# A change to a kernel

A Trainium2 kernel in Tile for eight cores. Each change is traced through the code before it is run; then its result is given, and at the end why.

## The inputs

From the reference program:

~~~python
D_MODEL = 1024
BATCH = 1
SEQ = 512
DEPTH = 2
DEC_BATCH = 1
DEC_SEQ = 1024
PAST_LEN = 128
N_MIXERS = 2
N_A_LAYERS = (DEPTH + 1) // 2
N_B_LAYERS = DEPTH // 2
A_HEADS = 8
A_Q_LORA = 384
A_KV_LORA = 256
A_NOPE = 128
A_ROPE = 64
A_V = 128
A_WIDTH = A_HEADS * A_V
A_IN = A_Q_LORA + A_KV_LORA + A_ROPE + A_WIDTH
ROPE_THETA = 10000.0
Q_BLOCK = 128
B_WIDTH = 2 * D_MODEL
B_GROUPS = 8
B_GROUP_DIM = B_WIDTH // B_GROUPS
B_CHUNK = 128
B_IN = 3 * B_WIDTH
RMS_EPS = 1e-6
LN_EPS = 1e-5
kernel_name = "hybrid_mla_gmlp_encoder"
_first_inputs = setup_float32
_narrow_inputs = setup_float32
~~~

The reference program's inputs, by name, type and shape, before any split over the cores:

~~~text
x_prompt: bfloat16 [1, 512, 1024]
x_sample: bfloat16 [1, 1024, 1024]
norm_g: bfloat16 [2, 1024]
final_g: bfloat16 [1024]
a_w_in: bfloat16 [1, 1024, 1728]
a_q_norm: bfloat16 [1, 384]
a_kv_norm: bfloat16 [1, 256]
a_w_q_up: bfloat16 [1, 384, 1536]
a_w_kv_up: bfloat16 [1, 256, 2048]
a_w_out: bfloat16 [1, 1024, 1024]
b_w_in: bfloat16 [1, 1024, 6144]
b_ln_g: bfloat16 [1, 2048]
b_ln_b: bfloat16 [1, 2048]
b_w_s: bfloat16 [1, 8, 128, 128]
b_b_s: bfloat16 [1, 8, 128]
b_w_out: bfloat16 [1, 2048, 1024]
~~~

## The kernel

This version passes the check below. Parts that the changes do not touch are left out, as marked.

~~~python
import contextlib
import ml_dtypes
import numpy as np
import concourse.bass as bass
import concourse.tile as tile
from concourse import mybir
from concourse.libnrt import (
    TRN2_NUM_CORES_PER_NODE,
    PhysicalAddress,
    get_dma_mask_from_physical,
    logical_to_physical_core_id,
)
G8 = [list(range(8))]
F32 = mybir.dt.float32
BF = mybir.dt.bfloat16
HF = mybir.dt.float16
AF = mybir.ActivationFunctionType
OP = mybir.AluOpType
AX = mybir.AxisListType
D = 1024
SCALE = float((128 + 64) ** -0.5)
def input_shard_spec():
    c = ("core_a", "core_b", "hbm")
    return {
        "x_prompt": (None, c, None),
        "x_sample": (None, c, None),
        "a_w_q_up": (None, None, c),
        "a_w_kv_up": (None, None, c),
    }
def _tables():
    inv = 10000.0 ** (-np.arange(0, 64, 2, dtype=np.float32) / 64)
    ang = np.arange(1024, dtype=np.float32)[:, None] * inv[None, :].astype(np.float32)
    ang = np.concatenate([ang, ang], axis=-1)
    cos, sin = np.cos(ang).astype(np.float32), np.sin(ang).astype(np.float32)
    qtab = np.concatenate([cos.T, sin.T], axis=0)
    sgn = np.concatenate([-sin[:, :32], sin[:, 32:]], axis=1)
    ktab = np.concatenate([cos, sgn], axis=1)
    return np.ascontiguousarray(qtab), np.ascontiguousarray(ktab)
def kernel(tc, ins, outs):
    nc = tc.nc
    qtab_np, ktab_np = _tables()
    qtab_d = nc.inline_tensor((qtab_np * SCALE).astype(np.float16), name="qtab_const")
# ... lines 43 to 46 left out
    quad_d = nc.inline_tensor(np.tile(np.eye(32, dtype=np.float32), (4, 4)), name="quad_const")
    pair_d = nc.inline_tensor(np.tile(np.eye(64, dtype=np.float32), (2, 2)), name="pair_const")
    es = contextlib.ExitStack()
    with es, tc.manual_schedule():
# ... lines 51 to 54 left out
        pss = es.enter_context(tc.psum_pool(name="pss", bufs=2))
        flip = [0]
        def big():
            return psb.tile([128, 1024], F32, name="psbig", tag="big")
        def small(shape=(128, 512), dt=F32, tag=None):
            if tag is None:
                flip[0] ^= 1
                tag = "sa" if flip[0] else "sb"
            return pss.tile(list(shape), dt, name="ps" + tag, tag=tag)
        ev_s = cst.tile([128, 2, 8, 3, 128], HF, name="ev_s")
        ev_p = cst.tile([128, 8, 6, 64], HF, name="ev_p")
        oall_s = cst.tile([128, 8, 128], HF, name="oall_s")
        oall_p = cst.tile([128, 8, 64], HF, name="oall_p")
        vp_all = cst.tile([128, 8, 128], BF, name="vp_all")
        svp_all = cst.tile([128, 8, 2, 64], BF, name="svp_all")
        fin1 = cst.tile([128, 2, 8, 256], BF, name="fin1")
        fin2 = cst.tile([128, 8, 512], BF, name="fin2")
# ... lines 72 to 74 left out
        ones_h = cst.tile([128, 128], HF, name="ones_h")
        nc.vector.memset(ones_h[:], 1.0)
        wz = cst.tile([128, 512], HF, name="wz")
        nc.vector.memset(wz[:], 0.0)
        mhalf = cst.tile([128, 4], F32, name="mhalf")
        nc.vector.memset(mhalf[:], -0.5)
        invn = cst.tile([128, 1], F32, name="invn")
        nc.vector.memset(invn[0:64, :], 1.0 / 384)
        nc.vector.memset(invn[64:128, :], 1.0 / 256)
        eps = cst.tile([128, 1], F32, name="eps")
        nc.vector.memset(eps[:], 1e-6)
        warm = big()
        def warm_up(n):
            for i in range(n):
                nc.tensor.matmul(warm[:, 0:512], lhsT=ones_h[:], rhs=wz[:], start=True, stop=True)
        warm_up(9)
        X = cst.tile([128, 3, 512], BF, name="X")
# ... lines 92 to 95 left out
        pairm = cst.tile([128, 128], F32, name="pairm")
        nc.scalar.dma_start(out=pairm[:], in_=pair_d[:, :])
        sq0 = sml.tile([128, 1], F32, name="sq0", tag="gl", bufs=1)
        nc.scalar.activation(sq0[:], eps[:, 0:1], AF.Sqrt)
        aes = contextlib.ExitStack()
        apool = aes.enter_context(tc.sbuf_pool(name="apool", bufs=1))
        W = {}
        w_in = ins["a_w_in"][0].rearrange("(k p) c -> p k c", p=128)
        w_outA = ins["a_w_out"][0].rearrange("(k p) c -> p k c", p=128)
        w_inB = ins["b_w_in"][0].rearrange("(k p) c -> p k c", p=128)
        w_outB = ins["b_w_out"][0].rearrange("(k p) c -> p k c", p=128)
        srcs = []
        for j in range(2):
            srcs.append((("wl", j), w_in[:, 4 * j:4 * j + 4, 0:704], 4, 704))
        for j in range(2):
            srcs.append((("ga", j), w_in[:, :, 704 + 512 * j:704 + 512 * (j + 1)], 8, 512))
        for j in range(2):
            srcs.append((("oa", j), w_outA[:, 4 * j:4 * (j + 1), :], 4, 1024))
        for nm, off in (("v", 2048), ("u", 0), ("g", 4096)):
            for j in range(4):
# ... lines 116 to 119 left out
        def prefetch(n=1, after=None):
            for _ in range(n):
                s = next(it, None)
                if s is None:
                    return
                key, src, a, b = s
                t = ring.tile([128, 4096], BF, name="w_%s%d" % key, tag="ring")
                tv = t[:, 0:a * b].rearrange("p (a b) -> p a b", a=a)
                d = nc.sync.dma_start(out=tv, in_=src)
                if after is not None:
                    tc.add_manual_dep(d.ins, after.ins.name, mybir.DependencyInfo(mybir.DependencyClass.Sync, mybir.DependencyReason.DATA))
                W[key] = tv
        def cload(eng, name, shape, dt, src, pool=cst):
            t = pool.tile(list(shape), dt, name=name)
            eng.dma_start(out=t[:], in_=src)
            return t
        identb = cload(nc.gpsimd, "identb", [128, 128], BF, identb_d[:, :])
        gr1 = cload(nc.gpsimd, "gr1", [16, 128], BF, ins["norm_g"].rearrange("l (k p) -> (l k) p", p=128))
        prefetch(1)
        ident = cload(nc.gpsimd, "ident", [128, 128], HF, ident_d[:, :])
        for h in range(2):
            nc.sync.dma_start(out=X[h * 64:(h + 1) * 64, 2, :], in_=x_p[:, h * 512:(h + 1) * 512])
        prefetch(1)
        pid = nc.gpsimd.partition_id()
        ktab_s = cload(nc.gpsimd, "ktab_s", [128, 128], F32, ktab_s_d[bass.ds(pid, 1), :, :].rearrange("o p c -> (o p) c"))
        ktab_p = cst.tile([128, 128], F32, name="ktab_p")
        nc.gpsimd.dma_start(out=ktab_p[64:128, :], in_=ktab_p_d[bass.ds(pid, 1), :, :].rearrange("o p c -> (o p) c"))
        gr2 = cst.tile([64, 128], BF, name="gr2")
        lng, lnb = ins["b_ln_g"][0], ins["b_ln_b"][0]
        nc.sync.dma_start(out=gr2[0:3, :], in_=ins["a_q_norm"][0].rearrange("(k p) -> k p", p=128))
        nc.sync.dma_start(out=gr2[3:5, :], in_=ins["a_kv_norm"][0].rearrange("(k p) -> k p", p=128))
        nc.sync.dma_start(out=gr2[5:21, :], in_=lng.rearrange("(k p) -> k p", p=128))
        nc.sync.dma_start(out=gr2[21:37, :], in_=lnb.rearrange("(k p) -> k p", p=128))
        gd = lng.rearrange("(g d p) -> g d p", d=2, p=128)
        nc.gpsimd.dma_start(out=gr2[37:39, :], in_=gd[bass.ds(pid, 1)].rearrange("o d p -> (o d) p"))
        gd = lnb.rearrange("(g d p) -> g d p", d=2, p=128)
        nc.gpsimd.dma_start(out=gr2[39:41, :], in_=gd[bass.ds(pid, 1)].rearrange("o d p -> (o d) p"))
        wkv = cload(nc.sync, "wkv", [128, 2, 256], BF, ins["a_w_kv_up"][0].rearrange("(k p) c -> p k c", p=128), apool)
        wq = cload(nc.sync, "wq", [128, 3, 192], BF, ins["a_w_q_up"][0].rearrange("(k p) c -> p k c", p=128), apool)
        prefetch(1)
        qtab = apool.tile([128, 1024], HF, name="qtab")
        def junk():
            return sml.tile([128, 512], BF, name="junk", tag="junk", bufs=2)
        def rstd_of(ss_ap, out_p, inv, eps, name):
            n = out_p.shape[-1]
            t = sml.tile([128, 4], F32, name=name + "_ms", tag="ms")
            nc.vector.tensor_scalar(t[:, 0:n], ss_ap, inv, eps, op0=OP.mult, op1=OP.add)
            nc.gpsimd.tensor_tensor(out_p, t[:, 0:n], mhalf[:, 0:n], op=OP.pow)
        def sq(src, acc, on_act):
            if on_act:
                nc.scalar.activation(junk()[:], src, AF.Square, accum_out=acc)
            else:
                nc.vector.scalar_tensor_tensor(junk()[:], src, 1.0, src, op0=OP.mult, op1=OP.mult, accum_out=acc)
        def root(src, out_s, out_r, scale, bias):
            nc.scalar.activation(out_s, src, AF.Sqrt, scale=scale, bias=bias)
            nc.vector.reciprocal(out_r, out_s)
        def scale_0(i, src, r, on_act=False):
            h0 = sml.tile([128, 512], HF, name="h0", tag="h0", bufs=3)
            if on_act:
                nc.scalar.activation(h0[:], src, AF.Copy, scale=r)
            else:
                nc.vector.tensor_scalar(h0[:], src, r, None, op0=OP.mult)
            return h0
        def scale_1(i, h0, g8, hT, tag=None):
            pT = small((128, 1024), HF, tag=tag)
            for j in range(4):
                nc.tensor.transpose(pT[:, j * 128:(j + 1) * 128], h0[:, j * 128:(j + 1) * 128], ident[:])
            nc.vector.tensor_tensor(
                hT[:, :, i * 64:(i + 1) * 64].rearrange("c (h j) t -> c h j t", h=2),
                pT[:, 0:512].rearrange("c (j h t) -> c h j t", j=4, h=2),
                g8.rearrange("c (h j) -> c h j", h=2).unsqueeze(3).to_broadcast([128, 2, 4, 64]), op=OP.mult)
# ... lines 191 to 194 left out
        ) as cc:
            s_ak, s_aq, s_ap, s_os, s_op, s_vp, s_svp, *s_fin = cc.sems
            hT = sml.tile([128, 8, 192], HF, name="hT", tag="hT", bufs=1)
            ssA = sml.tile([128, 3], F32, name="ssA", tag="ssq")
            X1 = cst.tile([128, 8, 192], F32, name="X1")
            sqB = cst.tile([128, 8, 192], BF, name="sqB")
            hR = sqB[:].bitcast(HF)[:, :, 0:128]
            gm1 = cst.tile([128, 16], F32, name="gm1")
            rsA = sml.tile([128, 6], F32, name="rsA", tag="rsA", bufs=1)
            epsx = sml.tile([128, 2], F32, name="epsx", tag="epsx", bufs=1)
# ... lines 205 to 218 left out
            nc.tensor.matmul(ptA[:, 0:2], lhsT=pairm[:], rhs=ssA[:, 0:2], start=True, stop=True)
            root(ptA[:, 0:2], rsA[:, 0:2], rsA[:, 2:4], 1.0 / D, eps[:, 0:1])
            for i in range(2):
                p0 = slice(i * 64, (i + 1) * 64)
                nc.vector.tensor_scalar(epsx[p0, 0:1], ptA[p0, i:i + 1], 1e-6 / D, 1e-12, op0=OP.mult, op1=OP.add)
                nc.vector.tensor_copy(epsx[p0, 1:2], rsA[p0, 2 + i:3 + i])
            warm_up(6)
            hs = [scale_0(0, X[:, 0], rsA[:, 2:3]), scale_0(1, X[:, 1], rsA[:, 3:4], True), None]
            def wl(k, a, b):
                return W[("wl", k // 4)][:, k % 4, a:b]
            K1, K2 = big(), big()
            ps_kv, ps_q = K1[:, 0:512], K2[:, 0:512]
            def lat_kv(ks):
                for k in ks:
                    nc.tensor.matmul(ps_kv[:, 0:320], lhsT=hR[:, k, :], rhs=wl(k, 384, 704), start=k == 0, stop=k == 7)
            def lat_q(ks):
                for k in ks:
                    nc.tensor.matmul(ps_q[:, 0:384], lhsT=hR[:, k, :], rhs=wl(k, 0, 384), start=k == 0, stop=k == 7)
            sq(X[:, 2], ssA[:, 2:3], True)
            lat_kv(range(4))
            lat_q(range(4))
            ptP = small(tag="sb")
            nc.tensor.matmul(ptP[:, 0:1], lhsT=pairm[:], rhs=ssA[:, 2:3], start=True, stop=True)
            scale_1(0, hs[0], gm1[:, 0:8], hT, "sa")
            scale_1(1, hs[1], gm1[:, 0:8], hT, "sa")
            nc.scalar.activation(rsA[:, 4:5], ptP[:, 0:1], AF.Sqrt, scale=1.0 / D, bias=eps[:, 0:1])
            lat_kv(range(4, 8))
            lat_q(range(4, 8))
            def lat_pm(ks):
                for k in ks:
                    f, l = k == 0, k == 7
                    nc.tensor.matmul(ps_p[0:64, 0:384], lhsT=hT[:, k, 128:192], rhs=wl(k, 0, 384), start=f, stop=l)
                    nc.tensor.matmul(ps_p[64:128, 0:320], lhsT=hT[:, k, 128:192], rhs=wl(k, 384, 704), start=f, stop=l)
            send_s = apool.tile([128, 6, 128], HF, name="send_s")
            send_p = apool.tile([128, 6, 64], HF, name="send_p")
            lat_s = apool.tile([128, 768], HF, name="lat_s")
            lat_p = apool.tile([128, 384], HF, name="lat_p")
            ss = sml.tile([128, 3], F32, name="lss", tag="lss")
            lrs = sml.tile([128, 3], F32, name="lrs", tag="lrs")
            def rope_k(psrc, tab, dst, lo, hi, nm):
                t1 = sml.tile([128, 64], F32, name=nm + "t1", tag="rk1", bufs=2)
                t2 = sml.tile([128, 64], F32, name=nm + "t2", tag="rk2", bufs=2)
                nc.vector.tensor_tensor(t1[lo:hi, :], psrc, tab[lo:hi, 0:64], op=OP.mult)
                nc.vector.tensor_tensor(t2[lo:hi, 0:32], psrc[:, 32:64], tab[lo:hi, 64:96], op=OP.mult)
                nc.vector.tensor_tensor(t2[lo:hi, 32:64], psrc[:, 0:32], tab[lo:hi, 96:128], op=OP.mult)
                nc.vector.tensor_tensor(dst.rearrange("p (a c) -> p a c", a=2), t1[lo:hi, :].unsqueeze(1).to_broadcast([hi - lo, 2, 64]),
                                        t2[lo:hi, :].unsqueeze(1).to_broadcast([hi - lo, 2, 64]), op=OP.add)
            sgA = apool.tile([128, 8, 192], BF, name="sgA")
            gps = {}
            def gate_mm(f):
                if f % 2 == 0:
                    gps[f // 2] = small(tag="sa")
                ps, wt = gps[f // 2], W[("ga", f // 4)]
                a = f % 2
                for k in range(8):
                    nc.tensor.matmul(ps[:, a * 192:(a + 1) * 192], lhsT=wt[:, k, (f % 4) * 128:(f % 4 + 1) * 128],
                                     rhs=hT[:, k, :], start=k == 0, stop=k == 7)
            def gate_act(f2):
                th = sml.tile([128, 384], F32, name="thA", tag="th", bufs=2)
                nc.scalar.activation(th[:], gps[f2][:, 0:384], AF.Tanh, scale=0.5)
                gps[f2] = (gps[f2], th)
            def gate_dve(f2):
                ps, th = gps[f2]
                nc.vector.scalar_tensor_tensor(sgA[:, f2 * 2:f2 * 2 + 2, :].rearrange("p a t -> p (a t)"),
                                               th[:], 1.0, ps[:, 0:384], op0=OP.add, op1=OP.mult)
            def gate_ev(f2):
                gate_act(f2)
                gate_dve(f2)
            later = []
            def gate(f2):
                gate_mm(2 * f2)
                gate_mm(2 * f2 + 1)
                gate_act(f2)
                later.append(lambda: gate_dve(f2))
            ktab_r = apool.tile([128, 128], F32, name="ktab_r")
            nc.vector.tensor_scalar(ktab_r[:], ktab_s[:], epsx[:, 1:2], None, op0=OP.mult)
            nc.scalar.activation(junk()[:, 0:256], ps_kv[:, 0:256], AF.Square, accum_out=ss[:, 1:2])
            root(ss[:, 1:2], ss[:, 1:2], lrs[:, 1:2], 1.0 / 256, epsx[:, 0:1])
            nc.vector.tensor_scalar(lat_s[:, 384:640], ps_kv[:, 0:256], lrs[:, 1:2], None, op0=OP.mult)
            rope_k(ps_kv[:, 256:320], ktab_r, lat_s[:, 640:768], 0, 128, "rs")
            nc.scalar.activation(junk()[:, 0:384], ps_q[:, 0:384], AF.Square, accum_out=ss[:, 0:1])
            nc.scalar.activation(ss[:, 0:1], ss[:, 0:1], AF.Sqrt, scale=1.0 / 384, bias=epsx[:, 0:1])
            def sq_p():
                j2 = junk()
                nc.scalar.activation(j2[0:64, 0:384], ps_p[0:64, 0:384], AF.Square, accum_out=ss[0:64, 2:3])
                nc.scalar.activation(j2[64:128, 0:256], ps_p[64:128, 0:256], AF.Square, accum_out=ss[64:128, 2:3])
            def rstd_lp():
                root(ss[:, 2:3], ss[:, 2:3], lrs[:, 2:3], invn[:, 0:1], eps[:, 0:1])
            def send(q, ts, pL):
                for j, t in enumerate(ts):
                    nc.tensor.transpose(pL[:, j * 128:(j + 1) * 128], lat_s[:, t * 128:(t + 1) * 128], ident[:])
                nc.vector.tensor_copy(send_s[:, 3 * q:3 * q + 3, :], pL[:, 0:384].rearrange("c (t n) -> c t n", t=3))
                sem = (s_ak, s_aq)[q]
                i_as = cc.remote_dma_broadcast_einops(
                    ev_s[:, q].rearrange("p r t n -> p r (t n)"), send_s[:, 3 * q:3 * q + 3, :].rearrange("p t n -> p (t n)"), remote_sem=sem, repeat="R p f -> S p R f")
                cc.wait_inc(sem, i_as, acquire=[ev_s[:, q]])
            pg = small((128, 1024), BF, tag="sa")
            nc.tensor.transpose(pg[:, 0:41], gr2[0:41, :], identb[0:41, 0:41])
            nc.vector.reciprocal(rsA[:, 5:6], rsA[:, 4:5])
            hs[2] = scale_0(2, X[:, 2], rsA[:, 5:6])
            send(0, (3, 4, 5), small((128, 1024), HF, tag="sb"))
            dq = nc.sync.dma_start(out=qtab[:], in_=qtab_d[:, :])
            tc.add_manual_dep(dq.ins, cc.last_trigger.ins.name, mybir.DependencyInfo(mybir.DependencyClass.Sync, mybir.DependencyReason.DATA))
            nc.vector.reciprocal(lrs[:, 0:1], ss[:, 0:1])
            nc.vector.tensor_scalar(lat_s[:, 0:384], ps_q[:, 0:384], lrs[:, 0:1], None, op0=OP.mult)
            gm2 = cst.tile([128, 41], F32, name="gm2")
            nc.vector.tensor_copy(gm2[:], pg[:, 0:41])
            wqh = apool.tile([128, 3, 256], HF, name="wqh")
            wkvh = apool.tile([128, 2, 256], HF, name="wkvh")
            for k in range(2):
                nc.scalar.activation(wkvh[:, k, :], wkv[:, k, :], AF.Copy, scale=gm2[:, 3 + k:4 + k])
            for k in range(3):
                nc.scalar.activation(wqh[:, k, 0:192], wq[:, k, :], AF.Copy, scale=gm2[:, k:k + 1])
            scale_1(2, hs[2], gm1[:, 0:8], hT, "sa")
            send(1, (0, 1, 2), small((128, 1024), HF, tag="sb"))
            nc.vector.tensor_scalar(wqh[:, :, 192:224], wqh[:, :, 160:192], -1.0, None, op0=OP.mult)
            nc.vector.tensor_copy(wqh[:, :, 224:256], wqh[:, :, 128:160])
            ps_p = big()[:, 0:512]
            lat_pm(range(8))
            sq_p()
            gate_mm(0)
            rstd_lp()
            rope_k(ps_p[64:128, 256:320], ktab_p, lat_p[64:128, 256:384], 64, 128, "rp")
            gate_mm(1)
            nc.vector.tensor_scalar(lat_p[:, 0:256], ps_p[:, 0:256], lrs[:, 2:3], None, op0=OP.mult)
            nc.vector.tensor_scalar(lat_p[0:64, 256:384], ps_p[0:64, 256:384], lrs[0:64, 2:3], None, op0=OP.mult)
            QT = apool.tile([128, 1536], HF, name="QT")
            QR = apool.tile([128, 1536], HF, name="QR")
            KT = apool.tile([128, 1536], HF, name="KT")
            V = apool.tile([128, 12, 128], HF, name="V")
            def lat(t, c):
                if c < 2:
                    return ev_s[:, int(t < 3), 4 * c:4 * c + 4, t % 3, :]
                return ev_p[:, :, t, :]
            def r3(ap, c):
                return ap.rearrange("p (r n) -> p r n", r=4 if c < 2 else 8)
            def proj_k(c, tag="sa", dve=False):
                ck = small(tag=tag)
                for k in range(2):
                    nc.tensor.matmul(r3(ck[:], c), lhsT=wkvh[:, k, 0:128], rhs=lat(3 + k, c), start=k == 0, stop=k == 1)
                (nc.vector.tensor_copy if dve else nc.scalar.copy)(KT[:, c * 512:(c + 1) * 512], ck[:])
            def proj_q(c, tag="sa"):
                cq = small(tag=tag)
                for k in range(3):
                    nc.tensor.matmul(r3(cq[:], c), lhsT=wqh[:, k, 0:128], rhs=lat(k, c), start=k == 0, stop=k == 2)
                nc.scalar.activation(QT[:, c * 512:(c + 1) * 512], cq[:], AF.Copy, scale=SCALE)
            def proj_r(c, tag="sa"):
                cr = small(tag=tag)
                for k in range(3):
                    nc.tensor.matmul(r3(cr[:], c), lhsT=wqh[:, k, 128:256], rhs=lat(k, c), start=k == 0, stop=k == 2)
                tb = qtab[:, 512:1024] if c == 1 else qtab[:, 0:512]
                nc.vector.tensor_tensor(QR[:, c * 512:(c + 1) * 512], cr[:], tb, op=OP.mult)
            def proj_v(c, tag="sa", act=False):
                cv = small(tag=tag)
                for i in range(4):
                    for k in range(2):
                        if c < 2:
                            nc.tensor.matmul(cv[:, i * 128:(i + 1) * 128], lhsT=ev_s[:, 0, 4 * c + i, k, :], rhs=wkvh[:, k, 128:256], start=k == 0, stop=k == 1)
                        else:
                            for a in range(2):
                                nc.tensor.matmul(cv[a * 64:(a + 1) * 64, i * 128:(i + 1) * 128], lhsT=ev_p[:, 2 * i + a, 3 + k, :], rhs=wkvh[:, k, 128:256],
                                                 start=k == 0, stop=k == 1)
                (nc.scalar.copy if act else nc.vector.tensor_copy)(V[:, c * 4:(c + 1) * 4, :], cv[:].rearrange("p (i d) -> p i d", i=4))
            osend_s = apool.tile([128, 8, 128], HF, name="osend_s")
            osend_p = apool.tile([128, 8, 64], HF, name="osend_p")
            st8 = {}
            NU = 10
            def subs(u):
                if u < 8:
                    return [(u * 128, 0, 0, 8)]
                return [(1024 + ((u - 8) * 2 + i) * 128, 512 * i, 8, 4) for i in range(2)]
            def att_S(u):
                S = big()
                for q0, off, v0, nk in subs(u):
                    for i, c in enumerate((0, 1) if u < 8 else (2,)):
                        o = S[:, off + i * 512:off + (i + 1) * 512]
                        nc.tensor.matmul(o, lhsT=QT[:, q0:q0 + 128], rhs=KT[:, c * 512:(c + 1) * 512], start=True, stop=False)
                        nc.tensor.matmul(r3(o, c), lhsT=QR[:, q0:q0 + 128], rhs=lat(5, c), start=False, stop=True)
                n = len(subs(u))
                nm = sml.tile([128, 2], F32, name="nm", tag="nm")
                nc.vector.reduce_max(nm[:, 0:n], S[:].rearrange("p (a c) -> p a c", a=n), axis=AX.X, negate=True)
                Pt = apool.tile([128, 1024], HF, name="Pt", tag="Pt", bufs=3)
                l = sml.tile([128, 2], F32, name="l", tag="l")
                w = 1024 // n
                for i in range(n):
                    nc.scalar.activation(Pt[:, i * w:(i + 1) * w], S[:, i * w:(i + 1) * w], AF.Exp, bias=nm[:, i:i + 1], accum_out=l[:, i:i + 1])
                st8[u] = (Pt, l)
            def att_T(u):
                Pt, l = st8[u]
                n = len(subs(u))
                r = sml.tile([128, 2], F32, name="r", tag="r")
                nc.vector.reciprocal(r[:, 0:n], l[:, 0:n])
                dgs = []
                for i in range(n):
                    dg = sml.tile([128, 128], HF, name="dg", tag="dg", bufs=5)
                    nc.gpsimd.tensor_scalar(dg[:], ident[:], r[:, i:i + 1], 0.5, op0=OP.mult, op1=OP.mult)
                    dgs.append(dg)
                PT = apool.tile([128, 1024], HF, name="PT", tag="PT", bufs=3)
                tp = small((128, 1024), HF, tag="sa")
                for kt in range(8):
                    nc.tensor.transpose(tp[:, kt * 128:(kt + 1) * 128], Pt[:, kt * 128:(kt + 1) * 128], ident[:])
                nc.vector.tensor_copy(PT[:], tp[:])
                st8[u] = (PT, dgs)
            blk = {"n": 0, "dg": []}
            def att_rb(u):
                _, dgs = st8[u]
                blk["dg"] += dgs
                if len(blk["dg"]) == 4:
                    rb = small(tag="sb")
                    for i in range(4):
                        nc.tensor.matmul(rb[:, i * 128:(i + 1) * 128], lhsT=ones_h[:], rhs=blk["dg"][i][:], start=True, stop=True)
                    rbs = sml.tile([128, 512], F32, name="rbs", tag="rbs", bufs=1)
                    nc.scalar.copy(rbs[:], rb[:])
                    blk["rbs"] = rbs
                    blk["dg"] = []
            def att_PV(u):
                PT, dgs = st8[u]
                for q0, off, v0, nk in subs(u):
                    j = blk["n"] % 4
                    if j == 0:
                        blk["po"] = small(tag="sb")
                    po = blk["po"]
                    for kt in range(nk):
                        nc.tensor.matmul(po[:, j * 128:(j + 1) * 128], lhsT=V[:, v0 + kt, :], rhs=PT[:, off + kt * 128:off + (kt + 1) * 128], start=kt == 0, stop=kt == nk - 1)
                    if j == 3:
                        later.append(lambda c=blk["n"] // 4, po=po, rbs=blk["rbs"]: evac(c, po, rbs))
                    blk["n"] += 1
            def evac(c, po, rbs):
                if c < 2:
                    dst = osend_s[:, 4 * c:4 * c + 4, :].rearrange("p s n -> p (s n)")
                else:
                    dst = osend_p[:].rearrange("p s n -> p (s n)")
                nc.vector.tensor_tensor(dst, po[:], rbs[:], op=OP.mult)
                if c == 1:
                    i_os = cc.remote_dma_broadcast_einops(oall_s[:], osend_s[:], remote_sem=s_os, rearrange="R p S f -> S p R f")
                    cc.wait_inc(s_os, i_os, acquire=[oall_s[:]])
            def flush():
                for fn in later:
                    fn()
                later.clear()
            ogT = apool.tile([128, 8, 192], HF, name="ogT")
            proj_k(0, "sa")
            proj_k(1, "sb", True)
            pL2 = small((128, 1024), HF, tag="sb")
            for j in range(3):
                nc.tensor.transpose(pL2[:, j * 128:(j + 1) * 128], lat_p[:, j * 128:(j + 1) * 128], ident[:])
            nc.vector.tensor_copy(send_p[:].rearrange("c (h j) t -> c h j t", h=2), pL2[:, 0:384].rearrange("c (j h t) -> c h j t", j=3, h=2))
            i_ap = cc.remote_dma_broadcast_einops(
                ev_p[:].rearrange("p r t n -> p r (t n)"), send_p[:].rearrange("p t n -> p (t n)"), remote_sem=s_ap, repeat="R p f -> S p R f")
            t_ap = cc.last_trigger
            cc.wait_inc(s_ap, i_ap, acquire=[ev_p[:]])
            prefetch(1, t_ap)
            ws = cload(nc.sync, "ws", [128, 8, 128], BF, ins["b_w_s"][0].rearrange("g p q -> p g q"), apool)
# ... lines 472 to 476 left out
            fgt = cst.tile([128, 512], BF, name="fgt")
            for h in range(2):
                nc.sync.dma_start(out=fgt[h * 64:(h + 1) * 64, :], in_=ins["final_g"][h * 512:(h + 1) * 512].partition_broadcast(64))
            fgq = cst.tile([128, 256], BF, name="fgq")
# ... lines 481 to 483 left out
            wsT = cst.tile([128, 8, 128], BF, name="wsT")
            wsr = cst.tile([128, 2, 128], BF, name="wsr")
            bsh = cst.tile([128, 8, 128], BF, name="bsh")
            bsho = cst.tile([128, 128], F32, name="bsho")
            bias_s = cst.tile([128, 16, 128], HF, name="bias_s")
            bias_o = cst.tile([128, 2, 128], F32, name="bias_o")
            wdup = cst.tile([128, 2, 2, 64], BF, name="wdup")
# ... lines 491 to 493 left out
            nc.gpsimd.tensor_scalar(bsh[:], bs_raw[:], 0.5, 1.0, op0=OP.mult, op1=OP.mult)
            def prep_1(_):
                pW = small((128, 1024), BF, tag="sb")
                for g in range(8):
                    nc.tensor.transpose(pW[:, g * 128:(g + 1) * 128], ws[:, g, :], identb[:])
                nc.scalar.activation(wsT[:].rearrange("p g q -> p (g q)"), pW[:], AF.Copy, scale=0.5)
            def prep_2(_):
                pW2 = small((128, 1024), BF, tag="sb")
                for qh in range(2):
                    nc.tensor.transpose(pW2[:, qh * 128:(qh + 1) * 128], wdup[:, qh].rearrange("p d c -> p (d c)"), identb[:])
                nc.scalar.activation(wsr[:].rearrange("p a b -> p (a b)"), pW2[:, 0:256], AF.Copy, scale=0.5)
            fill = {0: [(prep_1, 0)], 1: [(prep_2, 0), (proj_k, 2)], 2: [(gate, 2)], 3: [(proj_q, 2)], 4: [(proj_r, 2)],
                    5: [(lambda c: proj_v(c, act=True), 2)]}
            proj_v(0, "sa", True)
            proj_v(1, "sb")
            nc.scalar.activation(sq0[:], eps[:, 0:1], AF.Tanh)
            gate_act(0)
            proj_r(0, "sb")
            proj_q(0, "sa")
            gate_dve(0)
            proj_r(1, "sb")
            att_S(0)
            proj_q(1, "sa")
            att_S(1)
            gate(1)
# ... lines 519 to 527 left out
            def res(a):
                pp[a] = big()[:, 0:512] if a < 2 else small(tag="sb")[:]
                for h in ((a,) if a < 2 else (0, 1)):
                    for c in range(4):
                        for i in ((0, 1) if a < 2 else (2,)):
                            o = c * 128 + i * 64 if a < 2 else (h * 4 + c) * 64
                            nc.tensor.matmul(pp[a][:, o:o + 64], lhsT=X[:, i, c * 128:(c + 1) * 128], rhs=identb[:, h * 64:(h + 1) * 64], start=o == 0, stop=False)
# ... lines 535 to 550 left out
            i_op = cc.remote_dma_broadcast_einops(oall_p[:], osend_p[:], remote_sem=s_op, rearrange="R p S f -> S p R f")
            cc.wait_inc(s_op, i_op, acquire=[oall_p[:]])
            prefetch(2)
            gl = sml.tile([128, 1], F32, name="gl", tag="gl", bufs=1)
            nc.scalar.activation(gl[:], eps[:, 0:1], AF.Sqrt)
            hT2 = cst.tile([128, 8, 192], HF, name="hT2")
            rbc = cst.tile([128, 192], F32, name="rbc")
            TK = {0: (0, 128), 1: (128, 192)}
# ... lines 559 to 561 left out
                def mm(f, k):
                    o = (f % 4) * 128 if a < 2 else f * 64
                    nc.tensor.matmul(pp[a][:, o:o + n], lhsT=W[("oa", k // 4)][:, k % 4, f * 128:(f + 1) * 128], rhs=ogT[:, k, t0:t0 + n],
                                     start=False, stop=k == 7 and f % (last + 1) == last)
# ... lines 566 to 573 left out
            def statB(p):
                t0, t1 = TK[p]
                for f in range(8):
                    nc.tensor.matmul(B4[:, t0:t1], lhsT=ones_h[:], rhs=sqB[:, f, t0:t1], start=f == 0, stop=f == 7)
                nc.scalar.activation(rbc[:, t0:t1], B4[:, t0:t1], AF.Sqrt, scale=1.0 / D, bias=eps[:, 0:1])
                nc.vector.reciprocal(rbc[:, t0:t1], rbc[:, t0:t1])
                for f in range(8):
                    nc.vector.scalar_tensor_tensor(hT2[:, f, t0:t1], X1[:, f, t0:t1], gm1[:, 8 + f:9 + f], rbc[:, t0:t1], op0=OP.mult, op1=OP.mult)
# ... lines 582 to 603 left out
            vs = bpool.tile([128, 2048], BF, name="vs")
            vp = bpool.tile([128, 8, 128], BF, name="vp")
            uT = bpool.tile([128, 16, 192], BF, name="uT")
            svT = bpool.tile([128, 16, 128], BF, name="svT")
            svp_send = bpool.tile([128, 2, 8, 64], BF, name="svp_send")
            sT = bpool.tile([128, 16, 192], BF, name="sT")
            X1b = bpool.tile([128, 8, 192], BF, name="X1b")
            nc.gpsimd.tensor_copy(X1b[:], X1[:])
            def v_s(j, ps=None, mid=None):
                wt = W[("v", j)]
                ps = small() if ps is None else ps
                for k in range(8):
                    if k == 4 and mid is not None:
                        mid()
                    nc.tensor.matmul(ps[:, 0:512], lhsT=hT2[:, k, 0:128], rhs=wt[:, k, :], start=k == 0, stop=k == 7)
                if j == 0:
                    nc.scalar.activation(gl[:], eps[:, 0:1], AF.Gelu)
                nc.scalar.activation(vs[:, j * 512:(j + 1) * 512], ps[:, 0:512], AF.Gelu)
            def v_p(j):
                wv = W[("v", j)].rearrange("p k (s h d) -> p k s h d", s=2, h=2)
                ps = small()
                for k in range(8):
                    for h in range(2):
                        nc.tensor.matmul(ps[h * 64:(h + 1) * 64, 0:256].rearrange("p (s d) -> p s d", s=2), lhsT=hT2[:, k, 128:192], rhs=wv[:, k, :, h, :],
                                         start=k == 0, stop=k == 7)
                nc.scalar.activation(vp[:, 2 * j:2 * j + 2, :].rearrange("p s d -> p (s d)"), ps[:, 0:256], AF.Gelu)
# ... lines 630 to 642 left out
            stp = sml.tile([128, 2, 6], F32, name="stp", tag="stp")
            for j in range(2):
                nc.vector.bn_stats(stp[:, j, :], vp[:, 4 * j:4 * j + 4, :].rearrange("p s d -> p (s d)"))
            mvp = sml.tile([128, 2], F32, name="mvp", tag="mvp")
            nc.vector.bn_aggr(mvp[:], stp[:])
            m2 = sml.tile([128, 1], F32, name="m2", tag="m2")
            nc.vector.tensor_tensor(m2[:], mvp[:, 0:1], mvp[:, 0:1], op=OP.mult)
            nc.vector.tensor_tensor(mvp[:, 1:2], mvp[:, 1:2], m2[:], op=OP.add)
            rv = sml.tile([128, 2], F32, name="rv", tag="rv")
            def send_vp():
                pm = small()
                nc.tensor.matmul(pm[:, 0:2], lhsT=pairm[:], rhs=mvp[:], start=True, stop=True)
                mvq = sml.tile([128, 2], F32, name="mvq", tag="mvq")
                nc.vector.tensor_scalar(mvq[:], pm[:, 0:2], 0.5, None, op0=OP.mult)
                m3 = sml.tile([128, 1], F32, name="m3", tag="m3")
# ... lines 658 to 662 left out
                i_vp = cc.remote_dma_broadcast_einops(vp_all[:], vp[:], remote_sem=s_vp, rearrange="R p S f -> S p R f")
                cc.wait_inc(s_vp, i_vp, acquire=[vp_all[:]])
                t_vp.append(cc.last_trigger)
            t_vp = []
            v_s(3, None, send_vp)
            prefetch(2, t_vp[0])
            st = sml.tile([128, 4, 6], F32, name="st", tag="st")
            for j in range(4):
                nc.vector.bn_stats(st[:, j, :], vs[:, j * 512:(j + 1) * 512])
            mv = sml.tile([128, 2], F32, name="mv", tag="mv")
# ... lines 673 to 675 left out
            def feat_tiles(key, j, cb, mid=None):
                wt = W[(key, j)]
                for a2 in range(2):
                    ps = small()
                    for a in range(2):
                        f = a2 * 2 + a
                        for k in range(8):
                            nc.tensor.matmul(ps[:, a * 192:(a + 1) * 192], lhsT=wt[:, k, f * 128:(f + 1) * 128], rhs=hT2[:, k, :],
                                             start=k == 0, stop=k == 7)
                    cb(j * 4 + a2 * 2, ps)
                    if mid is not None:
                        mid(a2)
            def u_cb(f, ps):
                nc.scalar.activation(uT[:, f:f + 2, :].rearrange("p a t -> p (a t)"), ps[:, 0:384], AF.Gelu)
            def mix_s(f4):
                pv = small()
                for a in range(4):
                    f = f4 * 4 + a
                    nc.tensor.matmul(pv[:, a * 128:(a + 1) * 128], lhsT=vs[:, f * 128:(f + 1) * 128], rhs=wsT[:, f // 2, :], start=True, stop=True)
                for a in range(4):
                    f = f4 * 4 + a
                    nc.vector.scalar_tensor_tensor(svT[:, f, :], pv[:, a * 128:(a + 1) * 128], gm2[:, 5 + f:6 + f], bias_s[:, f, :], op0=OP.mult, op1=OP.add)
            def mix_p(h):
                pv = small()
                for c in range(4):
                    for qh in range(2):
                        nc.tensor.matmul(pv[:, c * 128:(c + 1) * 128], lhsT=vp_all[h * 64:(h + 1) * 64, 2 * c + qh, :], rhs=wsr[h * 64:(h + 1) * 64, qh, :],
                                         start=qh == 0, stop=qh == 1)
                nc.vector.scalar_tensor_tensor(svp_send[:, h].rearrange("p (c a) n -> p c (a n)", c=4), pv[:].rearrange("p (c n) -> p c n", c=4),
                                               gm2[:, 37 + h:38 + h], bias_o[:, h, :].unsqueeze(1).to_broadcast([128, 4, 128]), op0=OP.mult, op1=OP.add)
# ... lines 706 to 709 left out
            i_svp = cc.remote_dma_broadcast_einops(svp_all[:], svp_send[:], remote_sem=s_svp, rearrange="R p t S f -> S p R t f")
            cc.wait_inc(s_svp, i_svp, acquire=[svp_all[:]])
            prefetch(2, cc.last_trigger)
            feat_tiles("u", 2, u_cb, lambda a2: mix_s(a2))
# ... lines 714 to 717 left out
            def g_cb(f, ps):
                th = sml.tile([128, 384], F32, name="thB", tag="th", bufs=2)
                nc.scalar.activation(th[:], ps[:, 0:384], AF.Tanh, scale=0.5)
                sg = sml.tile([128, 384], BF, name="sgB", tag="sgB", bufs=2)
                nc.vector.scalar_tensor_tensor(sg[:], th[:], 1.0, ps[:, 0:384], op0=OP.add, op1=OP.mult)
                if f == 0:
                    nc.vector.tensor_tensor(uT[:, :, 128:192], uT[:, :, 128:192], svp_all[:].rearrange("p r t n -> p (r t) n"), op=OP.mult)
                nc.vector.tensor_tensor(sT[:, f:f + 2, :].rearrange("p a t -> p (a t)"), sg[:], uT[:, f:f + 2, :].rearrange("p a t -> p (a t)"), op=OP.mult)
# ... lines 726 to 729 left out
            fss = sml.tile([128, 4], F32, name="fss", tag="fss", bufs=1)
            PC = [(128, 64, 0), (0, 64, 0), (64, 32, 2), (96, 32, 3)]
            def store(i):
                t0, nt, a = PC[i]
                with tc.If(pid_sp == 0):
                    if i == 0:
                        o = outs[0][0].rearrange("(r t) (q c) -> q t r c", t=64, q=2)
                    else:
                        o = outs[1][0].rearrange("(r a t) (q c) -> a q t r c", a=128 // nt, t=nt, q=128 // nt)[a]
                    for q in range(128 // nt):
                        nc.sync.dma_start(out=o[q], in_=fin[i][q * nt:(q + 1) * nt])
# ... lines 741 to 754 left out
            def fin_b(i, ps):
                nt = PC[i][1]
                w = nt * 8
                yg = bpool.tile([128, 512], BF, name="yg", tag="yg", bufs=2)
                rs = sml.tile([128, 3], F32, name="frs", tag="rs")
# ... lines 760 to 765 left out
                for arm in tc.SwitchCoreId([mybir.EngineType.Pool], n=4 * TRN2_NUM_CORES_PER_NODE):
                    rank = arm.logical % 8
                    base = arm.logical - rank
                    def phys(r):
                        return logical_to_physical_core_id(base + r, arm.node_id_4, trn_type="TRN2")
# ... lines 771 to 774 left out
                    else:
                        n = sum(bin(get_dma_mask_from_physical(phys(r), dst)).count("1") for r in range(1, 8))
                        cc.wait_inc(s_fin[i], n, acquire=[fin_all[i]])
            ps = None
            for i in range(4):
# ... lines 780 to 790 left out
~~~

## The check

Each version is built for the chip and then run in the instruction-level simulator with its race detector on. The run must end, and the outputs must be finite and agree with the reference within bounds. A version can fail by a data race, a semaphore race, a deadlock, NaN or inf, wrong values, a read of memory that it has not written, or a refusal by the build. The simulator fills memory that was never written with NaN and refuses most reads of bytes that still belong to an earlier tile. Tile gives a tile its slot at its first write; tiles of one tag take their slots in the order in which the code first writes them, while other ready work may be reordered; a deadlock over slots is found when the kernel is built. The race detector takes semaphore waits and drains, with what follows from them, as order. Queue order serves between TensorE's matmuls and transposes, except in the row-tile case below; on another engine it does not order a compute instruction's write after an earlier compute instruction's read, whatever the distance. It also counts as data races, when nothing orders them, two engines on one PSUM bank and 32-partition quadrant, reads included; two matmuls from different row tiles of one tiling mode into one bank and quadrant; and two Pool instructions in which different Q7 cores both read or both write the same 16 partitions, the cores being counted from each operand's start partition. A wait on an engine's compute instruction covers its earlier compute instructions. Most reads of SBUF or PSUM bytes last written under another tensor's name are refused, padding included.

## Change 1, to the kernel above

~~~diff
--- before.py
+++ after.py
@@ -105,8 +105,8 @@
         w_inB = ins["b_w_in"][0].rearrange("(k p) c -> p k c", p=128)
         w_outB = ins["b_w_out"][0].rearrange("(k p) c -> p k c", p=128)
         srcs = []
-        for j in range(2):
-            srcs.append((("wl", j), w_in[:, 4 * j:4 * j + 4, 0:704], 4, 704))
+        srcs.append((("wl", 0), w_in[:, :, 384:704], 8, 320))
+        srcs.append((("wl", 1), w_in[:, :, 0:384], 8, 384))
         for j in range(2):
             srcs.append((("ga", j), w_in[:, :, 704 + 512 * j:704 + 512 * (j + 1)], 8, 512))
         for j in range(2):
@@ -135,7 +135,7 @@
             return t
         identb = cload(nc.gpsimd, "identb", [128, 128], BF, identb_d[:, :])
         gr1 = cload(nc.gpsimd, "gr1", [16, 128], BF, ins["norm_g"].rearrange("l (k p) -> (l k) p", p=128))
-        prefetch(1)
+        prefetch(2)
         ident = cload(nc.gpsimd, "ident", [128, 128], HF, ident_d[:, :])
         for h in range(2):
             nc.sync.dma_start(out=X[h * 64:(h + 1) * 64, 2, :], in_=x_p[:, h * 512:(h + 1) * 512])
@@ -148,16 +148,18 @@
         lng, lnb = ins["b_ln_g"][0], ins["b_ln_b"][0]
         nc.sync.dma_start(out=gr2[0:3, :], in_=ins["a_q_norm"][0].rearrange("(k p) -> k p", p=128))
         nc.sync.dma_start(out=gr2[3:5, :], in_=ins["a_kv_norm"][0].rearrange("(k p) -> k p", p=128))
+        wkv = cload(nc.sync, "wkv", [128, 2, 256], BF, ins["a_w_kv_up"][0].rearrange("(k p) c -> p k c", p=128), apool)
         nc.sync.dma_start(out=gr2[5:21, :], in_=lng.rearrange("(k p) -> k p", p=128))
         nc.sync.dma_start(out=gr2[21:37, :], in_=lnb.rearrange("(k p) -> k p", p=128))
         gd = lng.rearrange("(g d p) -> g d p", d=2, p=128)
         nc.gpsimd.dma_start(out=gr2[37:39, :], in_=gd[bass.ds(pid, 1)].rearrange("o d p -> (o d) p"))
         gd = lnb.rearrange("(g d p) -> g d p", d=2, p=128)
         nc.gpsimd.dma_start(out=gr2[39:41, :], in_=gd[bass.ds(pid, 1)].rearrange("o d p -> (o d) p"))
-        wkv = cload(nc.sync, "wkv", [128, 2, 256], BF, ins["a_w_kv_up"][0].rearrange("(k p) c -> p k c", p=128), apool)
-        wq = cload(nc.sync, "wq", [128, 3, 192], BF, ins["a_w_q_up"][0].rearrange("(k p) c -> p k c", p=128), apool)
-        prefetch(1)
+        wq = apool.tile([128, 3, 192], BF, name="wq")
         qtab = apool.tile([128, 1024], HF, name="qtab")
+        def load_after(trigger, out, in_):
+            d = nc.sync.dma_start(out=out, in_=in_)
+            tc.add_manual_dep(d.ins, trigger.ins.name, mybir.DependencyInfo(mybir.DependencyClass.Sync, mybir.DependencyReason.DATA))
         def junk():
             return sml.tile([128, 512], BF, name="junk", tag="junk", bufs=2)
         def rstd_of(ss_ap, out_p, inv, eps, name):
@@ -222,33 +224,21 @@
                 p0 = slice(i * 64, (i + 1) * 64)
                 nc.vector.tensor_scalar(epsx[p0, 0:1], ptA[p0, i:i + 1], 1e-6 / D, 1e-12, op0=OP.mult, op1=OP.add)
                 nc.vector.tensor_copy(epsx[p0, 1:2], rsA[p0, 2 + i:3 + i])
-            warm_up(6)
+            warm_up(4)
             hs = [scale_0(0, X[:, 0], rsA[:, 2:3]), scale_0(1, X[:, 1], rsA[:, 3:4], True), None]
-            def wl(k, a, b):
-                return W[("wl", k // 4)][:, k % 4, a:b]
-            K1, K2 = big(), big()
-            ps_kv, ps_q = K1[:, 0:512], K2[:, 0:512]
+            ps_kv, ps_q = small(tag="sb"), big()[:, 0:512]
             def lat_kv(ks):
                 for k in ks:
-                    nc.tensor.matmul(ps_kv[:, 0:320], lhsT=hR[:, k, :], rhs=wl(k, 384, 704), start=k == 0, stop=k == 7)
+                    nc.tensor.matmul(ps_kv[:, 0:320], lhsT=hR[:, k, :], rhs=W[("wl", 0)][:, k, :], start=k == 0, stop=k == 7)
             def lat_q(ks):
                 for k in ks:
-                    nc.tensor.matmul(ps_q[:, 0:384], lhsT=hR[:, k, :], rhs=wl(k, 0, 384), start=k == 0, stop=k == 7)
-            sq(X[:, 2], ssA[:, 2:3], True)
-            lat_kv(range(4))
-            lat_q(range(4))
-            ptP = small(tag="sb")
-            nc.tensor.matmul(ptP[:, 0:1], lhsT=pairm[:], rhs=ssA[:, 2:3], start=True, stop=True)
-            scale_1(0, hs[0], gm1[:, 0:8], hT, "sa")
-            scale_1(1, hs[1], gm1[:, 0:8], hT, "sa")
-            nc.scalar.activation(rsA[:, 4:5], ptP[:, 0:1], AF.Sqrt, scale=1.0 / D, bias=eps[:, 0:1])
-            lat_kv(range(4, 8))
-            lat_q(range(4, 8))
+                    nc.tensor.matmul(ps_q[:, 0:384], lhsT=hR[:, k, :], rhs=W[("wl", 1)][:, k, :], start=k == 0, stop=k == 7)
+            lat_kv(range(8))
             def lat_pm(ks):
                 for k in ks:
                     f, l = k == 0, k == 7
-                    nc.tensor.matmul(ps_p[0:64, 0:384], lhsT=hT[:, k, 128:192], rhs=wl(k, 0, 384), start=f, stop=l)
-                    nc.tensor.matmul(ps_p[64:128, 0:320], lhsT=hT[:, k, 128:192], rhs=wl(k, 384, 704), start=f, stop=l)
+                    nc.tensor.matmul(ps_p[0:64, 0:384], lhsT=hT[:, k, 128:192], rhs=W[("wl", 1)][:, k, :], start=f, stop=l)
+                    nc.tensor.matmul(ps_p[64:128, 0:320], lhsT=hT[:, k, 128:192], rhs=W[("wl", 0)][:, k, :], start=f, stop=l)
             send_s = apool.tile([128, 6, 128], HF, name="send_s")
             send_p = apool.tile([128, 6, 64], HF, name="send_p")
             lat_s = apool.tile([128, 768], HF, name="lat_s")
@@ -291,13 +281,15 @@
                 gate_act(f2)
                 later.append(lambda: gate_dve(f2))
             ktab_r = apool.tile([128, 128], F32, name="ktab_r")
-            nc.vector.tensor_scalar(ktab_r[:], ktab_s[:], epsx[:, 1:2], None, op0=OP.mult)
+            scale_1(0, hs[0], gm1[:, 0:8], hT, "sa")
             nc.scalar.activation(junk()[:, 0:256], ps_kv[:, 0:256], AF.Square, accum_out=ss[:, 1:2])
             root(ss[:, 1:2], ss[:, 1:2], lrs[:, 1:2], 1.0 / 256, epsx[:, 0:1])
             nc.vector.tensor_scalar(lat_s[:, 384:640], ps_kv[:, 0:256], lrs[:, 1:2], None, op0=OP.mult)
+            nc.vector.tensor_scalar(ktab_r[:], ktab_s[:], epsx[:, 1:2], None, op0=OP.mult)
             rope_k(ps_kv[:, 256:320], ktab_r, lat_s[:, 640:768], 0, 128, "rs")
-            nc.scalar.activation(junk()[:, 0:384], ps_q[:, 0:384], AF.Square, accum_out=ss[:, 0:1])
-            nc.scalar.activation(ss[:, 0:1], ss[:, 0:1], AF.Sqrt, scale=1.0 / 384, bias=epsx[:, 0:1])
+            sq(X[:, 2], ssA[:, 2:3], True)
+            warm_up(3)
+            lat_q(range(4))
             def sq_p():
                 j2 = junk()
                 nc.scalar.activation(j2[0:64, 0:384], ps_p[0:64, 0:384], AF.Square, accum_out=ss[0:64, 2:3])
@@ -312,36 +304,46 @@
                 i_as = cc.remote_dma_broadcast_einops(
                     ev_s[:, q].rearrange("p r t n -> p r (t n)"), send_s[:, 3 * q:3 * q + 3, :].rearrange("p t n -> p (t n)"), remote_sem=sem, repeat="R p f -> S p R f")
                 cc.wait_inc(sem, i_as, acquire=[ev_s[:, q]])
+            send(0, (3, 4, 5), small((128, 1024), HF, tag="sa"))
+            load_after(cc.last_trigger, wq[:], ins["a_w_q_up"][0].rearrange("(k p) c -> p k c", p=128))
+            lat_q(range(4, 8))
+            nc.scalar.activation(junk()[:, 0:384], ps_q[:, 0:384], AF.Square, accum_out=ss[:, 0:1])
+            nc.scalar.activation(ss[:, 0:1], ss[:, 0:1], AF.Sqrt, scale=1.0 / 384, bias=epsx[:, 0:1])
+            ptP = small(tag="sb")
+            nc.tensor.matmul(ptP[:, 0:1], lhsT=pairm[:], rhs=ssA[:, 2:3], start=True, stop=True)
+            root(ptP[:, 0:1], rsA[:, 4:5], rsA[:, 5:6], 1.0 / D, eps[:, 0:1])
+            hs[2] = scale_0(2, X[:, 2], rsA[:, 5:6])
             pg = small((128, 1024), BF, tag="sa")
             nc.tensor.transpose(pg[:, 0:41], gr2[0:41, :], identb[0:41, 0:41])
-            nc.vector.reciprocal(rsA[:, 5:6], rsA[:, 4:5])
-            hs[2] = scale_0(2, X[:, 2], rsA[:, 5:6])
-            send(0, (3, 4, 5), small((128, 1024), HF, tag="sb"))
-            dq = nc.sync.dma_start(out=qtab[:], in_=qtab_d[:, :])
-            tc.add_manual_dep(dq.ins, cc.last_trigger.ins.name, mybir.DependencyInfo(mybir.DependencyClass.Sync, mybir.DependencyReason.DATA))
             nc.vector.reciprocal(lrs[:, 0:1], ss[:, 0:1])
             nc.vector.tensor_scalar(lat_s[:, 0:384], ps_q[:, 0:384], lrs[:, 0:1], None, op0=OP.mult)
+            warm_up(2)
+            scale_1(2, hs[2], gm1[:, 0:8], hT, "sa")
             gm2 = cst.tile([128, 41], F32, name="gm2")
             nc.vector.tensor_copy(gm2[:], pg[:, 0:41])
+            send(1, (0, 1, 2), small((128, 1024), HF, tag="sa"))
+            load_after(cc.last_trigger, qtab[:], qtab_d[:, :])
+            scale_1(1, hs[1], gm1[:, 0:8], hT, "sa")
+            ps_p = small(tag="sb")
+            lat_pm(range(8))
+            sq_p()
             wqh = apool.tile([128, 3, 256], HF, name="wqh")
             wkvh = apool.tile([128, 2, 256], HF, name="wkvh")
             for k in range(2):
-                nc.scalar.activation(wkvh[:, k, :], wkv[:, k, :], AF.Copy, scale=gm2[:, 3 + k:4 + k])
+                nc.vector.tensor_scalar(wkvh[:, k, :], wkv[:, k, :], gm2[:, 3 + k:4 + k], None, op0=OP.mult)
+            gate_mm(0)
+            gate_mm(1)
+            rstd_lp()
+            rope_k(ps_p[64:128, 256:320], ktab_p, lat_p[64:128, 256:384], 64, 128, "rp")
+            nc.vector.tensor_scalar(lat_p[:, 0:256], ps_p[:, 0:256], lrs[:, 2:3], None, op0=OP.mult)
+            nc.vector.tensor_scalar(lat_p[0:64, 256:384], ps_p[0:64, 256:384], lrs[0:64, 2:3], None, op0=OP.mult)
             for k in range(3):
-                nc.scalar.activation(wqh[:, k, 0:192], wq[:, k, :], AF.Copy, scale=gm2[:, k:k + 1])
-            scale_1(2, hs[2], gm1[:, 0:8], hT, "sa")
-            send(1, (0, 1, 2), small((128, 1024), HF, tag="sb"))
+                nc.vector.tensor_scalar(wqh[:, k, 0:192], wq[:, k, :], gm2[:, k:k + 1], None, op0=OP.mult)
             nc.vector.tensor_scalar(wqh[:, :, 192:224], wqh[:, :, 160:192], -1.0, None, op0=OP.mult)
             nc.vector.tensor_copy(wqh[:, :, 224:256], wqh[:, :, 128:160])
-            ps_p = big()[:, 0:512]
-            lat_pm(range(8))
-            sq_p()
-            gate_mm(0)
-            rstd_lp()
-            rope_k(ps_p[64:128, 256:320], ktab_p, lat_p[64:128, 256:384], 64, 128, "rp")
-            gate_mm(1)
-            nc.vector.tensor_scalar(lat_p[:, 0:256], ps_p[:, 0:256], lrs[:, 2:3], None, op0=OP.mult)
-            nc.vector.tensor_scalar(lat_p[0:64, 256:384], ps_p[0:64, 256:384], lrs[0:64, 2:3], None, op0=OP.mult)
+            nc.scalar.activation(sq0[:], eps[:, 0:1], AF.Tanh)
+            gate_act(0)
+            gate_mm(2)
             QT = apool.tile([128, 1536], HF, name="QT")
             QR = apool.tile([128, 1536], HF, name="QR")
             KT = apool.tile([128, 1536], HF, name="KT")
@@ -457,9 +459,9 @@
                     fn()
                 later.clear()
             ogT = apool.tile([128, 8, 192], HF, name="ogT")
-            proj_k(0, "sa")
-            proj_k(1, "sb", True)
-            pL2 = small((128, 1024), HF, tag="sb")
+            proj_k(0, "sb")
+            proj_k(1, "sb")
+            pL2 = small((128, 1024), HF, tag="sa")
             for j in range(3):
                 nc.tensor.transpose(pL2[:, j * 128:(j + 1) * 128], lat_p[:, j * 128:(j + 1) * 128], ident[:])
             nc.vector.tensor_copy(send_p[:].rearrange("c (h j) t -> c h j t", h=2), pL2[:, 0:384].rearrange("c (j h t) -> c h j t", j=3, h=2))
@@ -498,24 +500,24 @@
                     nc.tensor.transpose(pW[:, g * 128:(g + 1) * 128], ws[:, g, :], identb[:])
                 nc.scalar.activation(wsT[:].rearrange("p g q -> p (g q)"), pW[:], AF.Copy, scale=0.5)
             def prep_2(_):
-                pW2 = small((128, 1024), BF, tag="sb")
+                pW2 = small((128, 1024), BF, tag="sa")
                 for qh in range(2):
                     nc.tensor.transpose(pW2[:, qh * 128:(qh + 1) * 128], wdup[:, qh].rearrange("p d c -> p (d c)"), identb[:])
                 nc.scalar.activation(wsr[:].rearrange("p a b -> p (a b)"), pW2[:, 0:256], AF.Copy, scale=0.5)
-            fill = {0: [(prep_1, 0)], 1: [(prep_2, 0), (proj_k, 2)], 2: [(gate, 2)], 3: [(proj_q, 2)], 4: [(proj_r, 2)],
+            fill = {0: [(proj_k, 2)], 1: [(gate, 2)], 2: [(prep_1, 0)], 6: [(prep_2, 0)], 3: [(proj_q, 2)], 4: [(proj_r, 2)],
                     5: [(lambda c: proj_v(c, act=True), 2)]}
+            gate_dve(0)
             proj_v(0, "sa", True)
             proj_v(1, "sb")
-            nc.scalar.activation(sq0[:], eps[:, 0:1], AF.Tanh)
-            gate_act(0)
+            gate_mm(3)
+            gate_act(1)
             proj_r(0, "sb")
             proj_q(0, "sa")
-            gate_dve(0)
+            gate_dve(1)
             proj_r(1, "sb")
             att_S(0)
             proj_q(1, "sa")
             att_S(1)
-            gate(1)
             for u in range(8):
                 att_T(u)
                 flush()
~~~

### Trace

1. Hunks in order.
 - `srcs`: `("wl",0)` becomes columns 384:704 for all 8 k (8x320). `("wl",1)` becomes columns 0:384 (8x384). Tag `ring`.
 - First `prefetch(1)` becomes `prefetch(2)`, and the third `prefetch(1)` goes.
 - `wkv` loads earlier. `wq` becomes a bare tile, filled later through `load_after`.
 - `ps_kv` moves from `big` to `sb`; `ps_q` stays in `big`. The latent matmuls index the new `wl`. `warm_up(4)`, then later `warm_up(3)` and `warm_up(2)`.
 - `scale_1(0)`, `send(0)`, `pg`, `scale_1(2)`, `send(1)` and `scale_1(1)` are reordered, all on `sa`. `ptP` and `ps_p` are on `sb`.
 - `wkvh` and `wqh` are scaled on VectorE. `gate_act(0)` and `gate_mm(2)` move before the projections.
 - `proj_k(0)` goes to `sb`, where `proj_k(1)` already was, and `pL2` goes to `sa`.
 - `fill` is rearranged, `prep_2` goes to `sa`, `gate_dve(0)`, `gate_mm(3)`, `gate_act(1)` and `gate_dve(1)` are placed, and `gate(1)` is removed.

2. Weight ring. Old loads before the first exchange: 1+1+1 = wl0, wl1, ga0. New loads: 2+1 = the same three keys. Sizes are 8·320 = 2560 and 8·384 = 3072 elements, both within 4096. `W[("wl", 0)][:, k, :]` is 320 wide and meets `ps_kv[:, 0:320]`; wl1 is 384 wide and meets `ps_q[:, 0:384]`. In `lat_pm`, rows 0:64 take wl1 (q) and rows 64:128 take wl0 (kv), as their widths 384 and 320 require. No stale `wl(...)` call is printed. `gate_mm(2)` and `gate_mm(3)` use `f // 4` = 0, so ga0; `gate(2)` uses f = 4, 5, so ga1, fetched by `prefetch(1, t_ap)` before the unit loop.

3. Late loads. Who writes `wq` before `wqh` reads it? `load_after(cc.last_trigger, wq[:], ...)` follows `send(0)`, and the `wqh` loop over k = 0..2 comes after it. `qtab` is loaded after `send(1)`, and `proj_r(0)` reads it later. The triggers do not wait for these DMAs, so these DMAs add no cycle between cores. `gm2` is written from `pg` before `wkvh`. Its scalars are F32 [128,1] and its inputs BF, which are legal VectorE operands; the Trainium skill's VectorE page allows a [P,1] scalar operand per partition.

4. Statistics. `ssA[:, 2:3]` is written by `sq(X[:, 2], ...)` before the `ptP` matmul reads it. `root(ptP...)` writes columns 4 and 5, and `scale_0(2)` reads column 5. `epsx` and `ktab_r` precede `rope_k`. `lat_q(range(4))` and `lat_q(range(4, 8))` have the transposes of `send(0)` between them, but `ps_q` is in a `big` tile while these write an `sa` tile. No start flag therefore clears the bits of the open group. The three `h0` tiles fit bufs=3.

5. Does `hT` have all columns before use? `scale_1(0)`, `scale_1(2)` and `scale_1(1)` all precede `gate_mm(0)`, and `lat_pm` reads 128:192 after `scale_1(2)`. Closed.

6. `big`. `warm` and `ps_q` are the live tiles. The pool's bufs line is left out, but the old code had K1 and K2 live together after `warm`, so at least two slots exist. The last write to `warm` is `warm_up(2)`, ahead of `att_S(0)`; `ps_q` is last read for `lat_s[:, 0:384]`. Both go free before `att_S(0)` and `att_S(1)`.

7. `sb`, two slots (`bufs=2`): `ps_kv`, `ptP`, `ps_p`, `proj_k(0)`, `proj_k(1)`, `proj_v(1)`. `ps_p` needs `ps_kv` free, whose last reader is the `rope_k` "rs", printed earlier. `proj_k(0)` needs `ptP` free, read by `root`. `proj_k(1)` needs `ps_p` free, whose `lat_p` readers are printed earlier. No inversion. `ptA` lies in left-out lines; its printed readers precede `ps_kv`.

8. `sa`, two slots, call them A and B:
 - pT0 in A, `send(0)` pL in B.
 - `pg` takes A after the pT0 multiply; pT2 takes B after the pL copy.
 - `send(1)` pL takes B after the pT2 multiply, which stands ahead of the `gm2` copy on VectorE.
 - pT1 takes A after the `gm2` copy.
 - `gps[0]` takes B after the `send_s` copy.
 - `gate_mm(2)` starts `gps[1]`, which takes A after the pT1 multiply.
 Now both slots hold gate tiles.

9. What frees A or B for the next `sa` tile? That tile is `pL2 = small((128, 1024), HF, tag="sa")`, first written by `nc.tensor.transpose(pL2[:, j * 128:...` . `gate_act(0)` has read `gps[0]`, but `gate_dve(0)` reads it again: `th[:], 1.0, ps[:, 0:384]`. That call is printed after `fill`, hence after `nc.vector.tensor_copy(send_p[:]..., pL2[:, 0:384]...)`. `gps[1]` is further off: `gate_mm(3)`, `gate_act(1)` and `gate_dve(1)` all come later still.

10. In printed order a cycle closes. The pL2 transposes wait for slot B. Slot B waits for `gate_dve(0)` on VectorE. On VectorE that instruction stands behind the `send_p` copy, which waits for the pL2 transposes. VectorE is a strict FIFO by the Trainium skill's PSUM page, so nothing passes a blocked copy at run time.

11. Can the build avoid it? `gate_dve(0)` depends only on `th` and `gps[0]`, not on pL2. If the builder hoists ready work past the blocked copy, B is freed and the order is feasible. The kernel, however, runs under `with es, tc.manual_schedule():`, and its `later`/`flush` lists and hand-placed VectorE calls indicate that the printed order is the schedule. How far that mode reorders cannot be read from the printed lines.

12. Did the older form have this inversion? There `gps[0]` alone was held on `sa`; `proj_k(0)`, `proj_v(0)` and `proj_q(0)` took turns on the other slot, and pL2 was on `sb`. It needed no hoisting, so it does not show that hoisting happens. The new code is the first printed place with three `sa` tiles open in printed order.

13. Remaining places. After `gate_dve(0)`, `proj_v(0)` and `proj_q(0)` share one `sa` slot with `gps[1]` held, and each is evacuated by its own copy. `gate(2)` in fill 1 holds one slot until the flush after `att_T(2)`, which uses the other. `th` has two buffers for acts 0 and 1. Key 6 of `fill` depends on a left-out loop line. `prep_2` reads `wdup`, filled in left-out lines before it, and `wsr` is used in `mix_p`.

14. Weighing. Weights, late loads, statistics, `big` and `sb` all close. The one open fault is the `sa` inversion: `gps[0]` and `gps[1]` hold both slots when pL2 must be written, and the releasing read stands behind pL2's own copy on VectorE. Under the hand-made order this is a slot deadlock met at build; only hoisting `gate_dve(0)` would save it. The forecast is a deadlock, with real doubt over that hoisting.

Verdict before the run: it deadlocks (chance of passing: 36 in 100).

### Result

The version deadlocked.

~~~text
concourse.bass_interp.DeadlockException: Deadlock detected!
Tile pssa_403 (needed by I-404, InstMatmult from kernel.py::466) is waiting for a slot of tag 'sa' of pool 'pss' (bufs=2); all of that tag's slots are held by pssa_344, pssa_379.
If the tiles on a line above must be live at the same time, raise bufs= for their tag or give some of them another tag.
Core 0, ins I-405, InstMatmult from kernel.py::466 deadlocked waiting for instruction I-404, InstMatmult from kernel.py::466 to start in instruction I-405
Core 0, ins I-406, InstMatmult from kernel.py::466 deadlocked waiting for instruction I-405, InstMatmult from kernel.py::466 to start in instruction I-406
Core 0, ins I-407, InstTensorCopy from kernel.py::467 deadlocked waiting for instruction I-405, InstMatmult from kernel.py::466 to complete in instruction I-407
Core 0, ins I-407, InstTensorCopy from kernel.py::467 deadlocked waiting for instruction I-404, InstMatmult from kernel.py::466 to complete in instruction I-407
Core 0, ins I-408, InstRemoteDMABroadcastHostgenTriggerAnt from kernel.py::468 deadlocked waiting for instruction I-407, InstTensorCopy from kernel.py::467 to complete in instruction I-408
Core 0, ins I-409, InstRemoteWaitInc from kernel.py::471 deadlocked waiting for instruction I-408, InstRemoteDMABroadcastHostgenTriggerAnt from kernel.py::468 to complete in instruction I-409
Core 0, ins I-411, InstDMACopy from kernel.py::128 deadlocked waiting for instruction I-408, InstRemoteDMABroadcastHostgenTriggerAnt from kernel.py::468 to complete in instruction I-411
Core 0, ins I-413, InstDMACopy from kernels/tile_own_a072e
~~~

## Trying a fix

Steps 9 and 10 found it: `pssa_403` is `pL2`, and `pssa_344` and `pssa_379` must be `gps[0]` and `gps[1]`. `I-407` is the `send_p` copy ahead of `gate_dve(0)`. The repair must issue that last read before `pL2`; doing so keeps the change's `sa` placement.

~~~diff
--- before.py
+++ after.py
@@ -344,4 +344,5 @@
             nc.scalar.activation(sq0[:], eps[:, 0:1], AF.Tanh)
             gate_act(0)
+            gate_dve(0)
             gate_mm(2)
             QT = apool.tile([128, 1536], HF, name="QT")
@@ -507,5 +508,4 @@
             fill = {0: [(proj_k, 2)], 1: [(gate, 2)], 2: [(prep_1, 0)], 6: [(prep_2, 0)], 3: [(proj_q, 2)], 4: [(proj_r, 2)],
                     5: [(lambda c: proj_v(c, act=True), 2)]}
-            gate_dve(0)
             proj_v(0, "sa", True)
             proj_v(1, "sb")
~~~

`gate_dve(0)` needs only `gps[0]` and `th`, both ready in order, so its slot frees before `pL2`. `gps[1]` keeps the other slot until `gate_dve(1)`; `pL2`, `proj_v(0)` and `proj_q(0)` then take turns on the first. `sgA` is still written once per pair. The build stopped early, so the rearranged `fill`, with its left-out loop and key 6, is the remaining risk. A pass is likely. Chance of passing: 84 in 100.

The patched version passed the check.

The run confirms that issuing `gate_dve(0)` before `pL2` cures the deadlock, and the rearranged `fill` passes with it; the patched version was not run on a chip. The `sa` placement stays. The price is that the `send_p` copy now stands behind `gate_dve(0)`, and so behind the `Tanh` of `gate_act(0)`. The repair need not issue that read first: returning `pL2` to `sb` is another candidate, which was not run. That `sgA` is written once per pair rests partly on left-out lines.

## Why change 1 failed

The rule, from the message, is that a tile waits while every slot of its tag is held; a slot comes back only after the last access to its tile. Under `tc.manual_schedule()`, a reader that stands, in its own engine's written order, behind work that needs the new tile cannot give the slot back. Before the change `pL2` was on `sb`, where it needed only the slot of the `pL` tile of `send(1)`, which the `send_s` copy frees; `proj_k(0)` was then on `sa`.

On a chip. The build stops while the instructions are being ordered, so no program exists and nothing reaches a chip.

The trace in hindsight. The forecast was right, and for the right cause. Steps 8 to 10 decided it, and their conclusion holds. Step 11's doubt is settled for this case: the builder did not hoist `gate_dve(0)` past the blocked copy. Step 6 (the bufs of the `big` pool), step 7 (`ptA`) and step 13 (the unit loop, `wdup`) leaned on left-out lines; the patched version passed, so no second fault showed there.

To carry over. When a change moves a PSUM tile to another tag or opens an accumulation tile earlier, list the tiles of that tag open in printed order and check that the last reader of one does not wait, through its data or its engine's order, for the first write that exceeds `bufs`. Printing that reader ahead of the write, as the patch does, is one way.
